# A change to a kernel

A Trainium2 kernel in Tile. Each change is traced through the code before it is run; then its result is given, and at the end why.

## The inputs

From the reference program:

~~~python
D_MODEL = 1024
BATCH = 1
SEQ = 1024
DEPTH = 1
HEAD_DIM = 64
N_HEADS_NA = 8
N_HEADS_DIL = 8
N_HEADS = N_HEADS_NA + N_HEADS_DIL
D_NA = N_HEADS_NA * HEAD_DIM
D_DIL = N_HEADS_DIL * HEAD_DIM
D_MIX = D_NA + D_DIL
D_FF = 2816
GRID_W = 64
NA_KH = 8
NA_KW = 16
NA_COL_BLOCK = 16
NA_COL_SPAN = 32
DIL_PATTERNS = ((128, 1), (512, 4), (2048, 16))
DIL_QBLOCK = 128
T5_BUCKETS = 32
T5_MAX_DIST = 1024
NORM_EPS = 1e-6
MASK_VALUE = -1e30
kernel_name = 'hybrid_na_dilated_macaron_layer'
_drawn_inputs = setup_inputs
def setup_inputs(seed: int = 0) -> dict:
    key = jax.random.key(seed)
    ks = jax.random.split(key, 20)
    def nrm(k, shape, scale):
        return jax.random.normal(k, shape, jnp.float32) * scale
    def gain(k, shape):
        return 1.0 + 0.05 * jax.random.normal(k, shape, jnp.float32)
    return {
        'x': nrm(ks[0], (BATCH, SEQ, D_MODEL), 1.0),
        'ffn1_pre_g': gain(ks[1], (DEPTH, D_MODEL)),
        'ffn1_w_gate': nrm(ks[2], (DEPTH, D_MODEL, D_FF), D_MODEL ** -0.5),
        'ffn1_w_up': nrm(ks[3], (DEPTH, D_MODEL, D_FF), D_MODEL ** -0.5),
        'ffn1_w_down': nrm(ks[4], (DEPTH, D_FF, D_MODEL), D_FF ** -0.5),
        'ffn1_post_g': gain(ks[5], (DEPTH, D_MODEL)),
        'mix_pre_g': gain(ks[6], (DEPTH, D_MODEL)),
        'w_qkv': nrm(ks[7], (DEPTH, D_MODEL, 3 * D_MIX), D_MODEL ** -0.5),
        'na_rel_bias': nrm(ks[8], (DEPTH, N_HEADS_NA, 2 * NA_KH - 1, 2 * NA_KW - 1), 0.5),
        't5_rel_bias': nrm(ks[9], (N_HEADS_DIL, T5_BUCKETS), 0.5),
        'na_out_g': gain(ks[10], (DEPTH, D_NA)),
        'dil_out_g': gain(ks[11], (DEPTH, D_DIL)),
        'w_out': nrm(ks[12], (DEPTH, D_MIX, D_MODEL), D_MIX ** -0.5),
        'mix_post_g': gain(ks[13], (DEPTH, D_MODEL)),
        'ffn2_pre_g': gain(ks[14], (DEPTH, D_MODEL)),
        'ffn2_w_gate': nrm(ks[15], (DEPTH, D_MODEL, D_FF), D_MODEL ** -0.5),
        'ffn2_w_up': nrm(ks[16], (DEPTH, D_MODEL, D_FF), D_MODEL ** -0.5),
        'ffn2_w_down': nrm(ks[17], (DEPTH, D_FF, D_MODEL), D_FF ** -0.5),
        'ffn2_post_g': gain(ks[18], (DEPTH, D_MODEL)),
    }
def setup_inputs(seed=0):
    import zlib
    import numpy as np
    out = dict(_drawn_inputs(seed))
    spreads = {}
    factors = {'ffn2_post_g': 3.675}
    for name, (base, spread) in spreads.items():
        noise = np.random.default_rng([zlib.crc32(name.encode()), seed]).standard_normal(out[name].shape)
        drawn = base * np.exp(spread * noise) if base else spread * noise
        out[name] = jnp.asarray(drawn.astype(out[name].dtype))
    for name, factor in factors.items():
        out[name] = (out[name] * factor).astype(out[name].dtype)
    return out
~~~

## The kernel

This version passes the check below. Parts that the changes do not touch are left out, as marked.

~~~python
from collections import deque
from contextlib import ExitStack
import numpy as np
import concourse.bass as bass
import concourse.tile as tile
from concourse import mybir
from concourse.masks import make_identity
F32 = mybir.dt.float32
F32R = mybir.dt.float32r
I32 = mybir.dt.int32
AF = mybir.ActivationFunctionType
ALU = mybir.AluOpType
PSUM = bass.MemoryType.PSUM
SEQ, D, DFF = 1024, 1024, 2816
P, T = 128, 512
KD = D // P
PARTS = ((0, 12), (12, 22))
EPS = 1e-6
NEG = -1e30
NP = 4
RW = 132
QK_ORDER = (4, 5, 6, 7, 0, 1, 2, 3)
class Ctx:
    def __init__(self, tc):
        self.tc, self.nc = tc, tc.nc
        self.todo = deque()
        self.late = deque()
    def tick(self, n=1):
        for _ in range(min(n, len(self.todo))):
            self.todo.popleft()()
    def flush(self):
        self.tick(len(self.todo))
    def after(self, task, depth=2):
        self.late.append(task)
        while len(self.late) > depth:
            self.late.popleft()()
class Weights:
    AHEAD = 2
    def __init__(self, c, srcs):
        self.c, self.srcs, self.ready = c, deque(srcs), deque()
    def fetch(self):
        c, nc = self.c, self.c.nc
        raw = c.wp.tile([P, 1024], F32, tag="raw", name="wraw")
        nc.sync.dma_start(raw, self.srcs.popleft())
        hi = c.wp.tile([P, 1024], F32R, tag="hi", name="whi")
        nc.scalar.copy(hi, raw)
        lo = c.wp.tile([P, 1024], F32R, tag="lo", name="wlo")
        nc.vector.tensor_sub(lo, raw, hi.bitcast(F32))
        self.ready.append((hi, lo))
    def next(self):
        while self.srcs and len(self.ready) <= self.AHEAD:
            self.fetch()
        return self.ready.popleft()
def down_srcs(wd):
    for _ in range(2):
        for f0, f1 in PARTS:
            yield from nat_srcs(wd, f0 // 2, f1 // 2)
def nat_srcs(w, i0, i1):
    for g in range(2):
        for i in range(i0, i1):
            yield w[g, i]
def qkv_srcs(wqk, wv):
    for _ in range(2):
        yield from nat_srcs(wv, 0, KD // 2)
        for p in QK_ORDER:
            yield wqk[p]
            yield wqk[8 + p]
def rstd_of(c, ss, n, scale):
    nc = c.nc
    v, y, e = [c.small.tile([P, 1], F32, tag=t, name=t) for t in ("v", "y", "e")]
    if ss.shape[1] == 2:
        nc.vector.tensor_add(v, ss[:, 0:1], ss[:, 1:2])
        ss = v
    nc.vector.tensor_scalar(v, ss, 1.0 / n, EPS, op0=ALU.mult, op1=ALU.add)
    nc.vector.tensor_scalar(y.bitcast(I32), v.bitcast(I32), 1, None, op0=ALU.logical_shift_right)
    nc.vector.tensor_scalar(y.bitcast(I32), y.bitcast(I32), -1.0, float(0x5F3759DF), op0=ALU.mult, op1=ALU.add)
    for i in range(3):
        nc.vector.scalar_tensor_tensor(e, y, v, y, op0=ALU.mult, op1=ALU.mult)
        s = scale if i == 2 else 1.0
        nc.vector.tensor_scalar(e, e, -0.5 * s, 1.5 * s, op0=ALU.mult, op1=ALU.add)
        nc.vector.tensor_mul(y, y, e)
    return y
def sumsq(c, x, ss):
    junk = c.xp.tile([P, D], F32, tag="xn", name="junk")
    c.nc.scalar.activation(junk[:, :x.shape[-1]], x, AF.Square, accum_out=ss)
def transpose_in(c, x, hi, lo, tag="tr", pool=None):
    nc = c.nc
    ps = (pool or c.pst).tile([P, 4, P], F32, tag=tag, name="trp")
    for j in range(4):
        nc.tensor.transpose(ps[:, j, :], x[:, j * P:(j + 1) * P], c.ident)
    nc.scalar.copy(hi, ps)
    nc.vector.tensor_sub(lo, ps, hi.bitcast(F32))
def prep_tile(c, x, t, gain, xhi, xlo):
    ss = c.small.tile([P, 1], F32, tag="ss", name="ss")
    sumsq(c, x, ss)
    r = rstd_of(c, ss, D, 1.0)
    xn = c.xp.tile([P, D], F32, tag="xn", name="xn")
    c.nc.vector.scalar_tensor_tensor(xn, x, r, gain, op0=ALU.mult, op1=ALU.mult)
    cols = slice(t * P, (t + 1) * P)
    for q in range(2):
        k = slice(4 * q, 4 * q + 4)
        transpose_in(c, xn[:, q * T:(q + 1) * T], xhi[:, k, cols], xlo[:, k, cols])
def load_gain(c, g):
    t = c.xp.tile([P, D], F32, tag="gain", name="gain")
    c.nc.gpsimd.dma_start(t, g.broadcast_to([P, D]))
    return t
def mm3(c, out, ahi, alo, bhi, blo, start, stop, resumed=False):
    mm = c.nc.tensor.matmul
    mm(out, ahi, bhi, start=start, stop=False, skip_group_check=resumed)
    mm(out, ahi, blo, start=False, stop=False, skip_group_check=resumed)
    mm(out, alo, bhi, start=False, stop=stop, skip_group_check=resumed)
def gemm_t(c, xhi, xlo):
    hi, lo = c.w.next()
    ps = c.psm.tile([P, T], F32, tag="mm", name="mmp")
    for k in range(KD):
        sl = slice(k * P, (k + 1) * P)
        mm3(c, ps, hi[:, sl], lo[:, sl], xhi[:, k, :], xlo[:, k, :], k == 0, k == KD - 1)
    return ps
def gemm_nat(c, lhs, sink):
    n = len(lhs)
    for dmh in range(2):
        acc = [c.psm.tile([P, T], F32, tag="mm", name="accp") for _ in range(4)]
        def mms(t, k, w):
            (ghi, glo), (hi, lo) = lhs[k], w
            sl, ws = slice(t * P, (t + 1) * P), slice(k % 2 * T, k % 2 * T + T)
            mm3(c, acc[t], ghi[:, sl], glo[:, sl], hi[:, ws], lo[:, ws], k == 0, k == n - 1)
        for i in range(n // 2 - 2):
            w = c.w.next()
            for k in (2 * i, 2 * i + 1):
                for t in range(4):
                    mms(t, k, w)
            c.tick()
        last = [(k, w) for k0 in (n - 4, n - 2) for w in [c.w.next()] for k in (k0, k0 + 1)]
        for t in range(4):
            for k, w in last:
                mms(t, k, w)
            sink(t, dmh, acc[t])
            if t % 2:
                c.tick()
class Products:
    ORDER = ("B11", "B21", "B22", "T1", "T3", "T2", "T4")
    def __init__(self, c, xa, xb):
        self.c, self.xa, self.xb, self.ops = c, xa, xb, {}
    def operand(self, name, xs, col):
        c, nc = self.c, self.c.nc
        op = (self.xa if name in self.ORDER[:2] else self.xb).tile([P, 4, 2, T], F32R, tag="k", name="xo")
        self.ops[name] = [op[:, k] for k in range(4)]
        for k in range(4):
            o = op[:, k]
            ps = c.pst.tile([P, 4, P], F32, tag="tr", name="trp")
            for t in range(4):
                nc.tensor.transpose(ps[:, t, :], xs[:, t, col + k * P:col + (k + 1) * P], c.ident)
            ps = ps.rearrange("p a b -> p (a b)")
            nc.scalar.copy(o[:, 0], ps)
            nc.vector.tensor_sub(o[:, 1], ps, o[:, 0].bitcast(F32))
    def first(self, a):
        self.operand("B11", a, 0)
        self.operand("B21", a, T)
    def rest(self, a, b):
        nc = self.c.nc
        a1, a2, b1, b2 = a[:, :, :T], a[:, :, T:], b[:, :, :T], b[:, :, T:]
        self.operand("B22", b, T)
        nc.vector.tensor_sub(a1, b1, a1)
        self.operand("T1", a, 0)
        nc.gpsimd.tensor_sub(b1, b2, b1)
        nc.vector.tensor_sub(b2, b2, a1)
        self.operand("T2", b, T)
        nc.vector.tensor_sub(a2, a2, b2)
        self.operand("T3", b, 0)
        self.operand("T4", a, T)
    def weights(self, src):
        c, nc = self.c, self.c.nc
        r = []
        for f in range(2):
            t = c.gw.tile([P, 2, T], F32, tag="raw", name="graw", bufs=4)
            nc.sync.dma_start(t.rearrange("p a b -> p (a b)"), src[f])
            r.append(t)
        (a11, a12), (a21, a22) = [(t[:, 0], t[:, 1]) for t in r]
        def split(x):
            o = c.gw.tile([P, 2, T], F32R, tag="op", name="wop", bufs=8)
            nc.scalar.copy(o[:, 0], x)
            nc.vector.tensor_sub(o[:, 1], x, o[:, 0].bitcast(F32))
            return o
        yield split(a11)
        yield split(a12)
        s = [c.gw.tile([P, 2, T], F32, tag="s", name="s", bufs=2) for _ in range(2)]
        s1, s2, s3, s4 = s[0][:, 0], s[0][:, 1], s[1][:, 0], s[1][:, 1]
        nc.gpsimd.tensor_add(s1, a21, a22)
        nc.gpsimd.tensor_sub(s2, s1, a11)
        yield split(s2)
        nc.gpsimd.tensor_sub(s3, a11, a21)
        yield split(s3)
        yield split(s1)
        nc.vector.tensor_sub(s4, a12, s2)
        yield split(s4)
        yield split(a22)
    def product(self, w, name, bank, start):
        for k, x in enumerate(self.ops[name]):
            sl = slice(k * P, (k + 1) * P)
            mm3(self.c, bank, w[:, 0, sl], w[:, 1, sl], x[:, 0], x[:, 1], start and k == 0, k == 3, not start)
    def matrix(self, src, tmp, out):
        c, nc = self.c, self.c.nc
        ws = self.weights(src)
        a, b, d = tmp
        def bank():
            return c.psm.tile([P, T], F32, tag="mm", name="mmp")
        x = bank()
        self.product(next(ws), "B11", x, True)
        nc.scalar.copy(a, x)
        yield
        y = bank()
        self.product(next(ws), "B21", y, True)
        out(0, 0, y, a)
        yield
        self.product(next(ws), "T2", x, False)
        nc.scalar.copy(b, x)
        yield
        z = bank()
        self.product(next(ws), "T3", z, True)
        yield
        self.product(next(ws), "T1", x, False)
        nc.scalar.copy(d, x)
        out(1, 1, z, d)
        yield
        self.product(next(ws), "B22", x, False)
        out(0, 1, x, None)
        yield
        self.product(next(ws), "T4", z, False)
        out(1, 0, z, b)
        yield
def gate_up(c, pr, wg, wu, gd):
    nc = c.nc
    def matrices():
        for p in range(DFF // (2 * P)):
            t = c.kp.tile([P, 8, T], F32, tag="k", name="g")
            g = [t[:, 2 * i:2 * i + 2] for i in range(2)]
            tmp = [t[:, i] for i in range(4, 8)]
            def gate(i, j, ps, sb, g=g):
                if sb is None:
                    nc.scalar.activation(g[i][:, j], ps, AF.Silu)
                    return
                nc.vector.tensor_add(g[i][:, j], ps, sb)
                nc.scalar.activation(g[i][:, j], g[i][:, j], AF.Silu)
            def up(i, j, ps, sb, g=g, p=p):
                if sb is not None:
                    nc.vector.tensor_add(sb, ps, sb)
                    nc.gpsimd.tensor_mul(g[i][:, j], g[i][:, j], sb)
                else:
                    nc.vector.tensor_mul(g[i][:, j], g[i][:, j], ps)
                if (i, j) in ((0, 1), (1, 0)):
                    nc.sync.dma_start(gd[2 * p + i], g[i])
            yield pr.matrix(wg[p], tmp[0:3], gate)
            yield pr.matrix(wu[p], (tmp[3], tmp[0], tmp[2]), up)
    prev = None
    for m in matrices():
        next(m)
        if prev:
            next(prev)
        next(m)
        if prev:
            next(prev)
        for _ in range(3):
            next(m)
        prev = m
    next(prev)
    next(prev)
def down_half(c, h, gd, gain, finish):
    nc = c.nc
    hs = c.kp.tile([P, 4, D], F32, tag="k", name="hs")
    ss = [c.small.tile([P, 2], F32, tag=f"fss{t}", name="fss") for t in range(4)]
    for pi, (f0, f1) in enumerate(PARTS):
        g = []
        for f in range(f0, f1):
            if (f - f0) % 4 == 0:
                g4 = c.kp.tile([P, 4, 2, T], F32R, tag="k", name="g4")
            raw = c.gr.tile([P, T], F32, tag="gr", name="gr")
            nc.gpsimd.dma_start(raw, gd[f][:, h])
            ghl = g4[:, (f - f0) % 4]
            nc.scalar.copy(ghl[:, 0], raw)
            nc.vector.tensor_sub(ghl[:, 1], raw, ghl[:, 0].bitcast(F32))
            g.append((ghl[:, 0], ghl[:, 1]))
        def sink(t, dmh, ps):
            o = hs[:, t, dmh * T:(dmh + 1) * T]
            if pi == 0:
                nc.scalar.copy(o, ps)
            else:
                nc.vector.tensor_add(o, ps, o)
                sumsq(c, o, ss[t][:, dmh:dmh + 1])
                nc.gpsimd.tensor_mul(o, o, gain[:, dmh * T:(dmh + 1) * T])
        gemm_nat(c, g, sink)
    for t in range(4):
        finish(t, hs[:, t, :], ss[t])
def bias_consts():
    d = np.arange(-255, 256)
    def bucket(rel):
        n = np.abs(rel)
        large = 8 + (np.log(np.maximum(n, 1) / 8.0) / np.log(128.0) * 8).astype(np.int64)
        large = np.minimum(large, 15)
        return np.where(rel > 0, 16, 0) + np.where(n < 8, n, large)
    onehot = np.zeros((32, 1022), np.float32)
    onehot[bucket(d), np.arange(511)] = 1.0
    onehot[bucket(4 * d), 511 + np.arange(511)] = 1.0
    lncount = np.empty((1, 1022), np.float32)
    lncount[0, :511] = np.where(np.abs(d) <= 64, 0.0, NEG)
    cnt = (np.abs(d) <= 64).astype(np.int64) + (d % 4 == 0)
    lncount[0, 511:] = np.where(cnt > 0, np.log(np.maximum(cnt, 1)), NEG)
    c = np.arange(P) % 8
    e = np.arange(8)
    m = np.zeros((P, 16, 3, 8), np.float32)
    m[:, :, 0] = np.where(e[None] >= c[:, None], 0.0, NEG)[:, None]
    m[:, :, 2] = np.where(e[None] < c[:, None], 0.0, NEG)[:, None]
    return onehot, lncount, m.reshape(P, 384)
def build_bias(c, rel, t5, onehot, lncount):
    nc = c.nc
    stk = c.dr.tile([8, 8, 15, 24], F32, name="stk")
    t5t = c.small.tile([32, 8], F32, tag="t5", name="t5t", bufs=1)
    nc.gpsimd.dma_start(t5t, t5.rearrange("h b -> b h"))
    for i in range(2):
        oh = c.xp.tile([P, D], F32, tag="xn", name="oh")
        cols = slice(511 * i, 511 * i + 511)
        nc.gpsimd.dma_start(oh[:32, :511], onehot[:, cols])
        lc = c.xp.tile([P, D], F32, tag="xn", name="lc")
        nc.gpsimd.dma_start(lc[:8, :511], lncount[:, cols].broadcast_to([8, 511]))
        ps = c.pst.tile([P, 4, P], F32, tag="tr", name="tabp").rearrange("p a b -> p (a b)")
        nc.tensor.matmul(ps[:8, :511], t5t, oh[:32, :511], start=True, stop=True)
        nc.vector.tensor_add(lc[:8, :511], ps[:8, :511], lc[:8, :511])
        g = c.gab[i]
        dst = bass.AP(tensor=g.tensor, offset=g.offset, ap=[[P * 640, 8], [641, P], [1, 511]])
        nc.gpsimd.dma_start(dst, lc[:8, :511].unsqueeze(1).broadcast_to([8, P, 511]))
    neg = c.xp.tile([P, D], F32, tag="xn", name="neg")
    nc.gpsimd.memset(neg[:, :384], NEG)
    nc.gpsimd.dma_start(c.nb.rearrange("h p r e -> p h (r e)"), neg[:, :384].unsqueeze(1).broadcast_to([P, 8, 384]))
    for cc in range(8):
        nc.gpsimd.dma_start(stk[cc], rel[:, :, 7 - cc:31 - cc])
    for r in range(16):
        r0 = min(max(r - 4, 0), 8)
        nc.gpsimd.dma_start(c.nb[:, r * 8:r * 8 + 8, r0:r0 + 8, :].rearrange("h c r e -> c h (r e)"),
                            stk[:, :, r0 - r + 7:r0 - r + 15, :].rearrange("c h r e -> c h (r e)"))
def qkv_half(c, h, xhi, xlo):
    nc = c.nc
    def sink(t, g, ps):
        vt = c.ev.tile([P, T], F32, tag="vt", name="vt")
        nc.scalar.copy(vt, ps)
        nc.gpsimd.dma_start(c.v[g][h * T + t * P:h * T + (t + 1) * P, :], vt)
    gemm_nat(c, [(xhi[:, k, :], xlo[:, k, :]) for k in range(KD)], sink)
    for p in QK_ORDER:
        for kind in range(2):
            ps = gemm_t(c, xhi, xlo)
            e = c.ev.tile([P, 2, T], F32R, tag="qk", name="qk")
            strip = kind == 0 and p < NP
            if kind == 0:
                sc = c.ev.tile([P, T], F32, tag="qs", name="qs")
                if strip:
                    nc.scalar.activation(sc.rearrange("p (s r c) -> p r s c", r=8, s=8),
                                         ps.rearrange("p (r s c) -> p r s c", r=8, s=8), AF.Copy, scale=0.125)
                else:
                    nc.scalar.activation(sc, ps, AF.Copy, scale=0.125)
            else:
                sc = ps
            nc.scalar.copy(e[:, 0], sc)
            nc.vector.tensor_sub(e[:, 1], sc, e[:, 0].bitcast(F32))
            d = c.qk[p][kind]
            for j in range(2):
                if strip:
                    dst = d[j].rearrange("p (s r c) -> p s (r c)", s=8, r=16)[:, :, h * 64:h * 64 + 64]
                    nc.gpsimd.dma_start(dst, e[:, j].bitcast(F32).rearrange("p (s x) -> p s x", s=8))
                else:
                    nc.gpsimd.dma_start(d[j, :, h * T:(h + 1) * T], e[:, j].bitcast(F32))
            c.tick()
def load_stack(c, p, hd):
    nc = c.nc
    st = c.kp.tile([P, 3, SEQ], F32R, tag="k", name="st")
    rows = slice(hd * 64, hd * 64 + 64)
    q, k = c.qk[p]
    for u in range(2):
        dst = slice(u * 64, u * 64 + 64)
        nc.gpsimd.dma_start(st[dst, 0, :], q[u, rows, :])
        nc.gpsimd.dma_start(st[dst, 1:3, :], k[:, rows, :].rearrange("j p n -> p j n"))
    return st
def softmax_rows(c, ps, bias, s, ex, pout, neg, den):
    c.nc.vector.tensor_tensor_reduce(out=s, in0=ps, in1=bias, scale=-1.0, scalar=3e38,
                                     op0=ALU.add, op1=ALU.min, accum_out=neg)
    c.nc.scalar.activation(pout, ex, AF.Exp, bias=neg, scale=-1.0, accum_out=den)
def transpose_blocks(c, src, n, eng):
    nc = c.nc
    ps = c.pspt.tile([P, 4, P], F32, tag="pt", name="ptp")
    for j in range(n):
        nc.tensor.transpose(ps[:, j, :], src[:, j * P:(j + 1) * P], c.ident)
    pt = c.ptp.tile([P, 4, P], F32, tag="pt", name="pt")
    (nc.scalar.copy if eng else nc.vector.tensor_copy)(pt[:, :n], ps[:, :n])
    return pt
class DilPair:
    def __init__(self, c, p, og):
        self.c, self.p, self.pi, self.og = c, p, p - NP, og
        nc, pi = c.nc, self.pi
        self.va = c.op.tile([P, 11, P], F32, tag="va", name="va")
        self.vb = c.vp.tile([P, 4, 2, P], F32, tag="vb", name="vb")
        v = c.v[1][:, pi * P:(pi + 1) * P]
        nc.sync.dma_start(self.va[:, 0:7], v[64:960, :].rearrange("(u p) f -> p u f", p=P))
        nc.sync.dma_start(self.va[:, 7:9], v[0:256, :].rearrange("(u p) f -> p u f", p=P))
        nc.sync.dma_start(self.va[:, 9:11], v[768:1024, :].rearrange("(u p) f -> p u f", p=P))
        for ci in range(4):
            nc.sync.dma_start(self.vb[:, ci], v.rearrange("(j i c) f -> c i j f", j=2, c=4)[ci])
    def outputs(self):
        c = self.c
        self.oa = c.op.tile([P, 8, P], F32, tag="oa", name="oa")
        self.sa = c.op.tile([P, 8, 4], F32, tag="sa", name="sa")
        self.ob = c.op.tile([P, 8, RW], F32, tag="ob", name="ob")
    def bias(self, hd):
        c, nc = self.c, self.c.nc
        g = c.gp.tile([P, 2, 384], F32, tag="g", name="g")
        for i in range(2):
            nc.sync.dma_start(g[:, i], c.gab[i][2 * self.pi + hd, :, 127:511])
        return g
    def head(self, hd, st, g):
        for part in (1, 0):
            for quad in range(2):
                self.quad(hd, st, g, part, quad)
    def quad(self, hd, st, g, part, quad):
        c, nc = self.c, self.c.nc
        po = []
        for un in range(2):
            ps = c.pss.tile([P, 2, 256], F32, tag="s", name="sp")
            s = c.pp.tile([P, 2, 256], F32, tag="s", name="s")
# ... lines 425 to 446 left out
    def outs(self, hd, part, quad, un, s, po):
        c, nc = self.c, self.c.nc
        if un == 0:
            po.append(c.pso.tile([P, 4, P], F32, tag="o", name="po"))
# ... lines 451 to 468 left out
    def regroup(self):
        c, nc = self.c, self.c.nc
        d = c.ob[self.pi]
        for ci in range(4):
            nc.sync.dma_start(d.rearrange("(j i c) w -> c i j w", j=2, c=4)[ci], self.ob[:, 2 * ci:2 * ci + 2, :])
        self.obn = c.op.tile([P, 8, RW], F32, tag="obn", name="obn")
        nc.sync.dma_start(self.obn, d.rearrange("(b p) w -> p b w", p=P))
        c.todo.append(lambda: None)
        c.todo.append(self.merge)
    def merge(self):
        c, nc, sa, obn = self.c, self.c.nc, self.sa, self.obn
        w = c.op.tile([P, 2, 8, 2], F32, tag="w", name="w")
        mn = c.op.tile([P, 8, 2], F32, tag="mn", name="mn")
# ... lines 482 to 486 left out
        dn = c.op.tile([P, 2, 8, 2], F32, tag="dn", name="dn")
# ... lines 488 to 493 left out
        def bc(i):
            return w[:, i].unsqueeze(3).broadcast_to([P, 8, 2, 64])
        def hv(a):
            return a.rearrange("p b (h f) -> p b h f", h=2)
# ... lines 498 to 501 left out
def na_v(c, p):
    vs = c.vp.tile([P, 8, P], F32, tag="vb", name="vs")
    src = c.v[0][:, p * P:(p + 1) * P].rearrange("(r s c) f -> r c s f", r=16, s=8)
    for r in range(16):
        c.nc.sync.dma_start(vs[r * 8:r * 8 + 8], src[r])
    return vs
def na_bias(c, p, hd):
    nb = c.gp.tile([P, 2, 384], F32, tag="g", name="nb")
    c.nc.sync.dma_start(nb[:, 0], c.nb[2 * p + hd].rearrange("p r e -> p (r e)"))
    c.nc.gpsimd.tensor_add(nb[:, 1], nb[:, 0], c.cmask)
    return nb
def na_head(c, p, hd, og, vs, st, nb, done):
    nc = c.nc
    kv = [st[:, 1 + i].rearrange("p (r w) -> p r w", r=16) for i in range(2)]
    for s in range(8):
        if s % 4 == 0:
            stt = c.at.tile([P, 2, 4], F32, tag="st", name="stt", bufs=3)
# ... lines 519 to 523 left out
        ps = c.pss.tile([P, 512], F32, tag="s", name="sp")
# ... lines 525 to 529 left out
        sb = c.pp.tile([P, 384], F32, tag="s", name="sb")
        pb = c.pp.tile([P, 384], F32, tag="pb", name="pb")
# ... lines 532 to 535 left out
        def outs(s=s, u=u, k0=k0, n=n, pb=pb, stt=stt, po=po):
            if u == 0:
                po.append(c.pso.tile([P, 4, P], F32, tag="o", name="po"))
# ... lines 539 to 543 left out
            rd = c.at.tile([P, 4], F32, tag="rd", name="rd", bufs=3)
# ... lines 545 to 551 left out
def group_norm_tile(c, og, b, gain, k0, strip, ot):
    nc = c.nc
    o = og[:, b, :]
    ss = c.small.tile([P, 1], F32, tag="ss", name="ss")
    junk = c.at.tile([P, 512], F32, tag="junk", name="junk")
    nc.scalar.activation(junk, o, AF.Square, accum_out=ss)
    r = rstd_of(c, ss, 512, 1.0)
    nc.vector.scalar_tensor_tensor(o, o, r, gain, op0=ALU.mult, op1=ALU.mult)
# ... lines 560 to 564 left out
    ps = c.pspt.tile([P, 4, P], F32, tag="pt", name="trp")
# ... lines 566 to 568 left out
        src = ps[:, :, hf * 64:hf * 64 + 64].rearrange("p k (r c) -> p k r c", r=8)
# ... lines 570 to 572 left out
def layer(tc, a, out):
    nc = tc.nc
    c = Ctx(tc)
    with ExitStack() as ctx:
        def pool(name, bufs, stack=ctx, **kw):
            return stack.enter_context(tc.tile_pool(name=name, bufs=bufs, **kw))
        def sub():
            return ctx.enter_context(ExitStack())
        def gemm_psum(stack):
            c.psm = pool("psm", 6, stack, space=PSUM, reuse_waits="tile")
            c.pst = pool("pst", 2, stack, space=PSUM, reuse_waits="tile")
        c.dr = pool("dr", 1, space=bass.MemoryType.DRAM)
        c.base = pool("base", 1)
        c.small = pool("small", 4)
        c.kp = pool("kp", 4)
        c.ident = c.base.tile([P, P], F32, name="ident")
        make_identity(nc, c.ident)
        c.gab = [c.dr.tile([8, P, 640], F32, name=f"gab{i}") for i in range(2)]
        c.nb = c.dr.tile([8, P, 16, 24], F32, name="nb")
        c.qk = [[c.dr.tile([2, P, SEQ], F32, name=f"qk{p}_{k}") for k in range(2)] for p in range(8)]
        c.v = [c.dr.tile([SEQ, 512], F32, name=f"v{g}") for g in range(2)]
        c.ob = [c.dr.tile([SEQ, RW], F32, name=f"ob{g}") for g in range(4)]
        gd = [[c.dr.tile([P, 2, T], F32, name=f"g{i}_{f}") for f in range(DFF // P)] for i in range(2)]
        x1 = [c.dr.tile([P, D], F32, name=f"x1_{t}") for t in range(8)]
        x2 = [c.dr.tile([P, D], F32, name=f"x2_{t}") for t in range(8)]
        x0 = [a["x"][t * P:(t + 1) * P, :] for t in range(8)]
        o = [out[t * P:(t + 1) * P, :] for t in range(8)]
        def srcs():
            yield from down_srcs(a["wd1"])
            yield from qkv_srcs(a["wqk"], a["wv"])
            for _ in range(2):
                yield from nat_srcs(a["wo"], 0, KD // 2)
        def k16():
            return c.kp.tile([P, 4, D], F32, tag="k", name="xn")
        def new_xt():
            return (c.xt.tile([P, KD, T], F32R, tag="xhi", name="xhi"),
                    c.xt.tile([P, KD, T], F32R, tag="xlo", name="xlo"))
        def finisher(h, src, dst, half, emit, later):
            def finish(t, hg, ss):
                def task():
                    x = c.xp.tile([P, D], F32, tag="x", name="x")
                    nc.gpsimd.dma_start(x, src[h * 4 + t])
                    r = rstd_of(c, ss, D, half)
                    nc.vector.scalar_tensor_tensor(x, hg, r, x, op0=ALU.mult, op1=ALU.add)
                    nc.gpsimd.dma_start(dst[h * 4 + t], x)
                    if emit is not None:
                        emit(t, x)
                if later:
                    c.todo.append(task)
                else:
                    task()
            return finish
        def normed(xn, x, gain):
            ss = c.small.tile([P, 1], F32, tag="ss", name="ss")
            if xn is x:
                junk = c.gw.tile([P, 2, T], F32, tag="s", name="junk", bufs=2).rearrange("p a b -> p (a b)")
            else:
                junk = xn
            nc.scalar.activation(junk, x, AF.Square, accum_out=ss)
            r = rstd_of(c, ss, D, 1.0)
            nc.vector.scalar_tensor_tensor(xn, x, r, gain, op0=ALU.mult, op1=ALU.mult)
        s2 = sub()
        with ExitStack() as s:
            gemm_psum(s)
            c.gw = pool("gw", 1, s, side="right")
            xb = pool("xb", 5, s)
            g1 = c.gw.tile([P, D], F32, tag="gain", name="gain")
            nc.gpsimd.dma_start(g1, a["ffn1_pre_g"].broadcast_to([P, D]))
            pr = Products(c, c.kp, xb)
            xs = []
            for h in range(2):
                xs.append(k16())
                for t in range(4):
                    x = xs[h][:, t, :]
                    (nc.sync if t % 2 else nc.scalar).dma_start(x, x0[h * 4 + t])
                    normed(x, x, g1)
                if h == 0:
                    pr.first(xs[0])
            pr.rest(*xs)
            gate_up(c, pr, a["wg1"], a["wu1"], gd[0])
        s1 = sub()
        gemm_psum(s1)
        c.wp = pool("wp", 3, s2, side="right", reuse_waits="tile")
        c.w = Weights(c, srcs())
        c.xp = pool("xp", 2, s1, side="right", reuse_waits="tile")
        c.xt = pool("xt", 2, s1, reuse_waits="tile")
        p1, g2 = load_gain(c, a["ffn1_post_g"]), load_gain(c, a["mix_pre_g"])
        c.todo.append(lambda: build_bias(c, a["na_rel_bias"], a["t5_rel_bias"], a["onehot"], a["lncount"]))
        mt = []
        with tc.tile_pool(name="gr", bufs=2, side="right", reuse_waits="tile") as c.gr:
            for h in range(2):
                mt.append(new_xt())
                down_half(c, h, gd[0], p1, finisher(h, x0, x1, 0.5, lambda t, x, h=h: prep_tile(c, x, t, g2, *mt[h]), True))
        with tc.tile_pool(name="ev", bufs=2, reuse_waits="tile") as c.ev:
            qkv_half(c, 0, *mt[0])
            c.flush()
            qkv_half(c, 1, *mt[1])
        s1.close()
        s3, s4 = sub(), sub()
        og = [c.kp.tile([P, 8, 512], F32, tag="k", name="og") for g in range(2)]
        for n, b in (("vp", 2), ("gp", 2), ("at", 1), ("pp", 4), ("ptp", 4)):
            setattr(c, n, pool(n, b, s4, side="right", reuse_waits="tile"))
        for n, b in (("pss", 3), ("pspt", 3), ("pso", 2)):
            setattr(c, n, pool(n, b, s4, space=PSUM, reuse_waits="tile"))
        def group_gain(name):
            t = c.at.tile([P, 512], F32, tag="gn", name="gn")
            nc.sync.dma_start(t, a[name].broadcast_to([P, 512]))
            return t
        c.cmask = c.at.tile([P, 384], F32, tag="cmask", name="cmask", bufs=1)
        nc.sync.dma_start(c.cmask, a["cmask"])
        heads = [(p, hd) for p in QK_ORDER for hd in range(2)]
        pairs, loaded = {}, deque()
        def load_head():
            if not heads:
                return
            p, hd = heads.pop(0)
            st = load_stack(c, p, hd)
            if hd == 0:
                pairs[p] = DilPair(c, p, og[1]) if p >= NP else na_v(c, p)
            loaded.append((pairs[p], st, pairs[p].bias(hd) if p >= NP else na_bias(c, p, hd)))
        def next_head():
            load_head()
            return loaded.popleft()
        with tc.tile_pool(name="op", bufs=2, reuse_waits="tile") as c.op:
            load_head()
            for p in range(NP, 2 * NP):
                for hd in range(2):
                    d, st, g = next_head()
                    if hd == 0:
                        d.outputs()
                    d.head(hd, st, g)
            vs, st, nb = next_head()
            na_head(c, 0, 0, og[0], vs, st, nb, lambda q: None)
            while c.late:
                c.late.popleft()()
            c.flush()
        s5 = sub()
        c.xt = pool("xt2", 2, s5, reuse_waits="tile")
        ot = [new_xt() for _ in range(2)]
        gn = [None, group_gain("dil_out_g")]
        for b in range(8):
            c.todo.append(lambda b=b: group_norm_tile(c, og[1], b, gn[1], 4, False, ot))
        def last(quad):
            c.flush()
            if gn[0] is None:
                gn[0] = group_gain("na_out_g")
            for b in range(4 * quad, 4 * quad + 4):
                c.todo.append(lambda b=b: group_norm_tile(c, og[0], b, gn[0], 0, True, ot))
        for p in range(NP):
            for hd in range(2):
                if p or hd:
                    vs, st, nb = next_head()
                    na_head(c, p, hd, og[0], vs, st, nb, last if (p, hd) == (NP - 1, 1) else lambda q: None)
        while c.late:
            c.late.popleft()()
        c.flush()
        s4.close()
        s6 = sub()
        gemm_psum(s6)
        c.xp = pool("xp2", 2, s5, reuse_waits="tile")
        p2, g3 = load_gain(c, a["mix_post_g"]), load_gain(c, a["ffn2_pre_g"])
        xs = []
        for h in range(2):
            xs.append(k16())
            hs, ss = [None] * 4, [c.small.tile([P, 2], F32, tag=f"fss{t}", name="fss") for t in range(4)]
            def sink(t, dmh, ps):
                if dmh == 0:
                    hs[t] = c.xp.tile([P, D], F32, tag="hs", name="hs", bufs=4)
                cols = slice(dmh * T, (dmh + 1) * T)
                sumsq(c, ps, ss[t][:, dmh:dmh + 1])
                nc.vector.tensor_mul(hs[t][:, cols], ps, p2[:, cols])
            gemm_nat(c, [(ot[h][0][:, k, :], ot[h][1][:, k, :]) for k in (4, 5, 6, 7, 0, 1, 2, 3)], sink)
            finish = finisher(h, x1, x2, 1.0, lambda t, x, h=h: normed(xs[h][:, t, :], x, g3), True)
            for t in range(4):
                finish(t, hs[t], ss[t])
            if h == 0:
                pr = Products(c, c.kp, None)
                c.todo.append(lambda: pr.first(xs[0]))
        c.flush()
        s6.close()
        s5.close()
        s2.close()
        with ExitStack() as s:
            gemm_psum(s)
            c.gw = pool("gw2", 1, s, side="right", reuse_waits="tile")
            pr.xb = pool("xb2", 5, s, reuse_waits="tile")
            pr.rest(*xs)
            gate_up(c, pr, a["wg2"], a["wu2"], gd[1])
        gemm_psum(ctx)
        c.wp = pool("wp2", 3, side="right", reuse_waits="tile")
        c.w = Weights(c, down_srcs(a["wd2"]))
        c.xp = pool("xp3", 2, side="right", reuse_waits="tile")
        c.gr = pool("gr2", 2, side="right", reuse_waits="tile")
        p3 = load_gain(c, a["ffn2_post_g"])
        for h in range(2):
            down_half(c, h, gd[1], p3, finisher(h, x2, o, 0.5, None, h == 0))
def _cols(w):
    return np.ascontiguousarray(w.reshape(-1, P, w.shape[1] // P, P).transpose(2, 1, 0, 3).reshape(-1, P, w.shape[0]))
def _rows(w):
    return np.ascontiguousarray(w.reshape(-1, 2, P, 2, T).transpose(3, 0, 2, 1, 4).reshape(2, -1, P, 2 * T))
def kernel(**inputs):
# ... lines 774 to 777 left out
    for f in ("1", "2"):
        arrays[f"wg{f}"] = _cols(x[f"ffn{f}_w_gate"][0]).reshape(-1, 2, P, D)
        arrays[f"wu{f}"] = _cols(x[f"ffn{f}_w_up"][0]).reshape(-1, 2, P, D)
        arrays[f"wd{f}"] = _rows(x[f"ffn{f}_w_down"][0])
    arrays["wqk"] = _cols(x["w_qkv"][0][:, :2 * D])
    arrays["wv"] = _rows(x["w_qkv"][0][:, 2 * D:])
    wo = x["w_out"][0]
    arrays["wo"] = _rows(np.concatenate([wo[D // 2:], wo[:D // 2]]))
    for n in ("ffn1_pre_g", "ffn1_post_g", "mix_pre_g", "na_out_g", "dil_out_g", "mix_post_g",
              "ffn2_pre_g", "ffn2_post_g"):
        arrays[n] = x[n]
    arrays["na_rel_bias"] = x["na_rel_bias"][0]
# ... lines 790 to 793 left out
    for n, v in arrays.items():
        feed[f"in_{n}_dram"] = np.ascontiguousarray(v)
        args[n] = nc.dram_tensor(f"in_{n}_dram", v.shape, mybir.dt.from_np(v.dtype), kind="ExternalInput").ap()
    out = nc.dram_tensor("out_0_dram", (SEQ, D), F32, kind="ExternalOutput").ap()
# ... lines 798 to 802 left out
~~~

## The check

Each version is built for the chip and then run in the instruction-level simulator with its race detector on. The run must end, and the outputs must be finite and agree with the reference within bounds. A version can fail by a data race, a semaphore race, a deadlock, NaN or inf, wrong values, a read of memory that it has not written, or a refusal by the build. The simulator fills memory that was never written with NaN and refuses most reads of bytes that still belong to an earlier tile. Tile gives a tile its slot at its first write; tiles of one tag take their slots in the order in which the code first writes them, while other ready work may be reordered; a deadlock over slots is found when the kernel is built.

## Change 1, to the kernel above

~~~diff
--- before.py
+++ after.py
@@ -67,15 +67,17 @@
             yield wqk[8 + p]
 def rstd_of(c, ss, n, scale):
     nc = c.nc
-    v, y, e = [c.small.tile([P, 1], F32, tag=t, name=t) for t in ("v", "y", "e")]
-    if ss.shape[1] == 2:
-        nc.vector.tensor_add(v, ss[:, 0:1], ss[:, 1:2])
-        ss = v
+    w = ss.shape[1]
+    v, y, e = [c.small.tile([P, 4], F32, tag=t, name=t)[:, :w] for t in ("v", "y", "e")]
     nc.vector.tensor_scalar(v, ss, 1.0 / n, EPS, op0=ALU.mult, op1=ALU.add)
     nc.vector.tensor_scalar(y.bitcast(I32), v.bitcast(I32), 1, None, op0=ALU.logical_shift_right)
     nc.vector.tensor_scalar(y.bitcast(I32), y.bitcast(I32), -1.0, float(0x5F3759DF), op0=ALU.mult, op1=ALU.add)
     for i in range(3):
-        nc.vector.scalar_tensor_tensor(e, y, v, y, op0=ALU.mult, op1=ALU.mult)
+        if w == 1:
+            nc.vector.scalar_tensor_tensor(e, y, v, y, op0=ALU.mult, op1=ALU.mult)
+        else:
+            nc.vector.tensor_mul(e, y, y)
+            nc.vector.tensor_mul(e, e, v)
         s = scale if i == 2 else 1.0
         nc.vector.tensor_scalar(e, e, -0.5 * s, 1.5 * s, op0=ALU.mult, op1=ALU.add)
         nc.vector.tensor_mul(y, y, e)
@@ -90,19 +92,24 @@
         nc.tensor.transpose(ps[:, j, :], x[:, j * P:(j + 1) * P], c.ident)
     nc.scalar.copy(hi, ps)
     nc.vector.tensor_sub(lo, ps, hi.bitcast(F32))
-def prep_tile(c, x, t, gain, xhi, xlo):
-    ss = c.small.tile([P, 1], F32, tag="ss", name="ss")
-    sumsq(c, x, ss)
+def norm_pair(c, xs, outs, gain, junks=None):
+    ss = c.small.tile([P, 2], F32, tag="ss", name="ss")
+    for i in range(2):
+        c.nc.scalar.activation((junks or outs)[i], xs[i], AF.Square, accum_out=ss[:, i:i + 1])
     r = rstd_of(c, ss, D, 1.0)
-    xn = c.xp.tile([P, D], F32, tag="xn", name="xn")
-    c.nc.vector.scalar_tensor_tensor(xn, x, r, gain, op0=ALU.mult, op1=ALU.mult)
-    cols = slice(t * P, (t + 1) * P)
-    for q in range(2):
-        k = slice(4 * q, 4 * q + 4)
-        transpose_in(c, xn[:, q * T:(q + 1) * T], xhi[:, k, cols], xlo[:, k, cols])
+    for i in range(2):
+        c.nc.vector.scalar_tensor_tensor(outs[i], xs[i], r[:, i:i + 1], gain, op0=ALU.mult, op1=ALU.mult)
+def prep_pair(c, xs, t, gain, xhi, xlo):
+    xn = [c.xp.tile([P, D], F32, tag="xn", name="xn") for _ in range(2)]
+    norm_pair(c, xs, xn, gain)
+    for i in range(2):
+        cols = slice((t + i) * P, (t + i + 1) * P)
+        for q in range(2):
+            k = slice(4 * q, 4 * q + 4)
+            transpose_in(c, xn[i][:, q * T:(q + 1) * T], xhi[:, k, cols], xlo[:, k, cols])
 def load_gain(c, g):
     t = c.xp.tile([P, D], F32, tag="gain", name="gain")
-    c.nc.gpsimd.dma_start(t, g.broadcast_to([P, D]))
+    c.nc.sync.dma_start(t, g.broadcast_to([P, D]))
     return t
 def mm3(c, out, ahi, alo, bhi, blo, start, stop, resumed=False):
     mm = c.nc.tensor.matmul
@@ -177,7 +184,7 @@
             r.append(t)
         (a11, a12), (a21, a22) = [(t[:, 0], t[:, 1]) for t in r]
         def split(x):
-            o = c.gw.tile([P, 2, T], F32R, tag="op", name="wop", bufs=8)
+            o = c.gw.tile([P, 2, T], F32R, tag="op", name="wop", bufs=5)
             nc.scalar.copy(o[:, 0], x)
             nc.vector.tensor_sub(o[:, 1], x, o[:, 0].bitcast(F32))
             return o
@@ -228,11 +235,11 @@
         self.product(next(ws), "T4", z, False)
         out(1, 0, z, b)
         yield
-def gate_up(c, pr, wg, wu, gd):
+def gate_up(c, pr, wg, wu, gd, rest):
     nc = c.nc
     def matrices():
         for p in range(DFF // (2 * P)):
-            t = c.kp.tile([P, 8, T], F32, tag="k", name="g")
+            t = (c.kp if p else pr.xb).tile([P, 8, T], F32, tag="k", name="g")
             g = [t[:, 2 * i:2 * i + 2] for i in range(2)]
             tmp = [t[:, i] for i in range(4, 8)]
             def gate(i, j, ps, sb, g=g):
@@ -251,12 +258,21 @@
                     nc.sync.dma_start(gd[2 * p + i], g[i])
             yield pr.matrix(wg[p], tmp[0:3], gate)
             yield pr.matrix(wu[p], (tmp[3], tmp[0], tmp[2]), up)
+    ms = matrices()
+    early = [next(ms), next(ms)]
+    for m in early:
+        next(m)
+        next(m)
+    rest()
     prev = None
-    for m in matrices():
-        next(m)
+    for m in early + list(ms):
+        started = m in early
+        if not started:
+            next(m)
         if prev:
             next(prev)
-        next(m)
+        if not started:
+            next(m)
         if prev:
             next(prev)
         for _ in range(3):
@@ -264,10 +280,10 @@
         prev = m
     next(prev)
     next(prev)
-def down_half(c, h, gd, gain, finish):
+def down_half(c, h, gd, gains, finish):
     nc = c.nc
     hs = c.kp.tile([P, 4, D], F32, tag="k", name="hs")
-    ss = [c.small.tile([P, 2], F32, tag=f"fss{t}", name="fss") for t in range(4)]
+    ss = c.small.tile([P, 2, 4], F32, tag="fss", name="fss")
     for pi, (f0, f1) in enumerate(PARTS):
         g = []
         for f in range(f0, f1):
@@ -285,11 +301,11 @@
                 nc.scalar.copy(o, ps)
             else:
                 nc.vector.tensor_add(o, ps, o)
-                sumsq(c, o, ss[t][:, dmh:dmh + 1])
-                nc.gpsimd.tensor_mul(o, o, gain[:, dmh * T:(dmh + 1) * T])
+                sumsq(c, o, ss[:, dmh, t:t + 1])
+                nc.gpsimd.tensor_mul(o, o, gains[0][:, dmh * T:(dmh + 1) * T])
         gemm_nat(c, g, sink)
-    for t in range(4):
-        finish(t, hs[:, t, :], ss[t])
+    for t in (0, 2):
+        finish(t, [hs[:, t + i, :] for i in range(2)], ss[:, :, t:t + 2])
 def bias_consts():
     d = np.arange(-255, 256)
     def bucket(rel):
@@ -336,7 +352,7 @@
         r0 = min(max(r - 4, 0), 8)
         nc.gpsimd.dma_start(c.nb[:, r * 8:r * 8 + 8, r0:r0 + 8, :].rearrange("h c r e -> c h (r e)"),
                             stk[:, :, r0 - r + 7:r0 - r + 15, :].rearrange("c h r e -> c h (r e)"))
-def qkv_half(c, h, xhi, xlo):
+def qkv_half(c, h, xhi, xlo, ready=None):
     nc = c.nc
     def sink(t, g, ps):
         vt = c.ev.tile([P, T], F32, tag="vt", name="vt")
@@ -367,6 +383,8 @@
                 else:
                     nc.gpsimd.dma_start(d[j, :, h * T:(h + 1) * T], e[:, j].bitcast(F32))
             c.tick()
+        if ready and p == QK_ORDER[2]:
+            ready()
 def load_stack(c, p, hd):
     nc = c.nc
     st = c.kp.tile([P, 3, SEQ], F32R, tag="k", name="st")
@@ -607,66 +625,73 @@
         def new_xt():
             return (c.xt.tile([P, KD, T], F32R, tag="xhi", name="xhi"),
                     c.xt.tile([P, KD, T], F32R, tag="xlo", name="xlo"))
-        def finisher(h, src, dst, half, emit, later):
+        def finisher(h, src, dst, half, emit, later, eng=nc.gpsimd):
             def finish(t, hg, ss):
                 def task():
-                    x = c.xp.tile([P, D], F32, tag="x", name="x")
-                    nc.gpsimd.dma_start(x, src[h * 4 + t])
-                    r = rstd_of(c, ss, D, half)
-                    nc.vector.scalar_tensor_tensor(x, hg, r, x, op0=ALU.mult, op1=ALU.add)
-                    nc.gpsimd.dma_start(dst[h * 4 + t], x)
+                    xs = []
+                    for i in range(2):
+                        xs.append(c.xp.tile([P, D], F32, tag="x", name="x"))
+                        nc.gpsimd.dma_start(xs[i], src[h * 4 + t + i])
+                    s = c.small.tile([P, 2], F32, tag="s2", name="s2")
+                    nc.vector.tensor_add(s, ss[:, 0], ss[:, 1])
+                    r = rstd_of(c, s, D, half)
+                    for i in range(2):
+                        nc.vector.scalar_tensor_tensor(xs[i], hg[i], r[:, i:i + 1], xs[i], op0=ALU.mult, op1=ALU.add)
+                        eng.dma_start(dst[h * 4 + t + i], xs[i])
                     if emit is not None:
-                        emit(t, x)
+                        emit(t, xs)
                 if later:
                     c.todo.append(task)
                 else:
                     task()
             return finish
-        def normed(xn, x, gain):
-            ss = c.small.tile([P, 1], F32, tag="ss", name="ss")
-            if xn is x:
-                junk = c.gw.tile([P, 2, T], F32, tag="s", name="junk", bufs=2).rearrange("p a b -> p (a b)")
-            else:
-                junk = xn
-            nc.scalar.activation(junk, x, AF.Square, accum_out=ss)
-            r = rstd_of(c, ss, D, 1.0)
-            nc.vector.scalar_tensor_tensor(xn, x, r, gain, op0=ALU.mult, op1=ALU.mult)
         s2 = sub()
         with ExitStack() as s:
             gemm_psum(s)
             c.gw = pool("gw", 1, s, side="right")
-            xb = pool("xb", 5, s)
-            g1 = c.gw.tile([P, D], F32, tag="gain", name="gain")
-            nc.gpsimd.dma_start(g1, a["ffn1_pre_g"].broadcast_to([P, D]))
+            xb = pool("xb", 6, s)
+            g1 = c.gw.tile([P, D], F32, tag="op", name="gain", bufs=5)
             pr = Products(c, c.kp, xb)
             xs = []
-            for h in range(2):
+            def normed(h):
                 xs.append(k16())
                 for t in range(4):
-                    x = xs[h][:, t, :]
-                    (nc.sync if t % 2 else nc.scalar).dma_start(x, x0[h * 4 + t])
-                    normed(x, x, g1)
-                if h == 0:
-                    pr.first(xs[0])
-            pr.rest(*xs)
-            gate_up(c, pr, a["wg1"], a["wu1"], gd[0])
+                    (nc.sync if t % 2 else nc.scalar).dma_start(xs[h][:, t, :], x0[h * 4 + t])
+                    if h + t == 0:
+                        nc.sync.dma_start(g1, a["ffn1_pre_g"].broadcast_to([P, D]))
+                for t in (0, 2):
+                    x = [xs[h][:, t + i, :] for i in range(2)]
+                    junk = [c.gw.tile([P, D], F32, tag="s", name="junk", bufs=2) for _ in range(2)]
+                    norm_pair(c, x, x, g1, junk)
+            def rest():
+                normed(1)
+                pr.rest(*xs)
+            normed(0)
+            pr.first(xs[0])
+            gate_up(c, pr, a["wg1"], a["wu1"], gd[0], rest)
         s1 = sub()
         gemm_psum(s1)
         c.wp = pool("wp", 3, s2, side="right", reuse_waits="tile")
         c.w = Weights(c, srcs())
         c.xp = pool("xp", 2, s1, side="right", reuse_waits="tile")
         c.xt = pool("xt", 2, s1, reuse_waits="tile")
-        p1, g2 = load_gain(c, a["ffn1_post_g"]), load_gain(c, a["mix_pre_g"])
+        gains = []
+        c.todo.append(lambda: gains.extend(load_gain(c, a[n]) for n in ("ffn1_post_g", "mix_pre_g")))
         c.todo.append(lambda: build_bias(c, a["na_rel_bias"], a["t5_rel_bias"], a["onehot"], a["lncount"]))
         mt = []
         with tc.tile_pool(name="gr", bufs=2, side="right", reuse_waits="tile") as c.gr:
             for h in range(2):
                 mt.append(new_xt())
-                down_half(c, h, gd[0], p1, finisher(h, x0, x1, 0.5, lambda t, x, h=h: prep_tile(c, x, t, g2, *mt[h]), True))
+                down_half(c, h, gd[0], gains, finisher(
+                    h, x0, x1, 0.5, lambda t, x, h=h: prep_pair(c, x, t, gains[1], *mt[h]), True))
         with tc.tile_pool(name="ev", bufs=2, reuse_waits="tile") as c.ev:
             qkv_half(c, 0, *mt[0])
             c.flush()
-            qkv_half(c, 1, *mt[1])
+            stacks = {}
+            def ready():
+                for hd in range(2):
+                    stacks[NP, hd] = load_stack(c, NP, hd)
+            qkv_half(c, 1, *mt[1], ready)
         s1.close()
         s3, s4 = sub(), sub()
         og = [c.kp.tile([P, 8, 512], F32, tag="k", name="og") for g in range(2)]
@@ -686,7 +711,7 @@
             if not heads:
                 return
             p, hd = heads.pop(0)
-            st = load_stack(c, p, hd)
+            st = stacks.get((p, hd)) or load_stack(c, p, hd)
             if hd == 0:
                 pairs[p] = DilPair(c, p, og[1]) if p >= NP else na_v(c, p)
             loaded.append((pairs[p], st, pairs[p].bias(hd) if p >= NP else na_bias(c, p, hd)))
@@ -734,38 +759,39 @@
         xs = []
         for h in range(2):
             xs.append(k16())
-            hs, ss = [None] * 4, [c.small.tile([P, 2], F32, tag=f"fss{t}", name="fss") for t in range(4)]
+            hs, ss = [None] * 4, c.small.tile([P, 2, 4], F32, tag="fss", name="fss")
             def sink(t, dmh, ps):
                 if dmh == 0:
                     hs[t] = c.xp.tile([P, D], F32, tag="hs", name="hs", bufs=4)
                 cols = slice(dmh * T, (dmh + 1) * T)
-                sumsq(c, ps, ss[t][:, dmh:dmh + 1])
+                sumsq(c, ps, ss[:, dmh, t:t + 1])
                 nc.vector.tensor_mul(hs[t][:, cols], ps, p2[:, cols])
             gemm_nat(c, [(ot[h][0][:, k, :], ot[h][1][:, k, :]) for k in (4, 5, 6, 7, 0, 1, 2, 3)], sink)
-            finish = finisher(h, x1, x2, 1.0, lambda t, x, h=h: normed(xs[h][:, t, :], x, g3), True)
-            for t in range(4):
-                finish(t, hs[t], ss[t])
+            finish = finisher(h, x1, x2, 1.0, lambda t, x, h=h: norm_pair(
+                c, x, [xs[h][:, t + i, :] for i in range(2)], g3), True)
+            for t in (0, 2):
+                finish(t, hs[t:t + 2], ss[:, :, t:t + 2])
             if h == 0:
                 pr = Products(c, c.kp, None)
                 c.todo.append(lambda: pr.first(xs[0]))
+        s6.close()
         c.flush()
-        s6.close()
         s5.close()
         s2.close()
         with ExitStack() as s:
             gemm_psum(s)
             c.gw = pool("gw2", 1, s, side="right", reuse_waits="tile")
-            pr.xb = pool("xb2", 5, s, reuse_waits="tile")
-            pr.rest(*xs)
-            gate_up(c, pr, a["wg2"], a["wu2"], gd[1])
+            pr.xb = pool("xb2", 6, s, reuse_waits="tile")
+            gate_up(c, pr, a["wg2"], a["wu2"], gd[1], lambda: pr.rest(*xs))
         gemm_psum(ctx)
         c.wp = pool("wp2", 3, side="right", reuse_waits="tile")
         c.w = Weights(c, down_srcs(a["wd2"]))
-        c.xp = pool("xp3", 2, side="right", reuse_waits="tile")
-        c.gr = pool("gr2", 2, side="right", reuse_waits="tile")
-        p3 = load_gain(c, a["ffn2_post_g"])
+        c.gr = pool("gr2", 4, side="right", reuse_waits="tile")
+        c.xp = pool("xp3", 4, side="right", reuse_waits="tile")
+        gains = []
+        c.todo.append(lambda: gains.append(load_gain(c, a["ffn2_post_g"])))
         for h in range(2):
-            down_half(c, h, gd[1], p3, finisher(h, x2, o, 0.5, None, h == 0))
+            down_half(c, h, gd[1], gains, finisher(h, x2, o, 0.5, None, h == 0, nc.gpsimd if h == 0 else nc.sync))
 def _cols(w):
     return np.ascontiguousarray(w.reshape(-1, P, w.shape[1] // P, P).transpose(2, 1, 0, 3).reshape(-1, P, w.shape[0]))
 def _rows(w):
~~~

### Trace

1. The hunks, in order.
- `rstd_of`: width `w`, tiles `[P, 4]` cut to `[:, :w]` under tags `v`, `y`, `e`; the add of two halves leaves.
- `norm_pair` and `prep_pair` replace `prep_tile`: tag `ss` is `[P, 2]`, two `xn` tiles; `load_gain` moves to `nc.sync`.
- `split`: tag `op` goes from 8 to 5 slots.
- `gate_up`: the tile of p=0 comes from `pr.xb`; two matrices start before `rest()`.
- `down_half`: `gains` list, one `fss` tile `[P, 2, 4]`, finish by pairs.
- `qkv_half`: `ready` callback after p=6.
- `layer`: paired `finisher` with `eng`, `normed(h)`, `xb` 6 slots, `g1` under tag `op`, late gain loads, preloaded `stacks`, `s6.close()` before `c.flush()`, `gr2` 4 and `xp3` 4 slots.

2. `rstd_of` shapes. `group_norm_tile` passes `[P, 1]`, so w=1 and `scalar_tensor_tensor(e, y, v, y, ...)` takes v as a `[P, 1]` scalar. With w=2, v cannot be a per-partition scalar; the branch uses `tensor_mul(e, y, y)` and `tensor_mul(e, e, v)`, which gives the same y·y·v. All operands are fp32 in SBUF. `y.bitcast(I32)` keeps 4-byte elements on the slice. Columns w to 3 are never written; does anyone read them? Every access goes through the `[:, :w]` slice, so no.

3. Sums of squares. `sumsq(c, o, ss[:, dmh, t:t + 1])` writes for dmh 0,1 and t 0..3, all 8 columns, only when pi is 1. `finish` for t=0 gets `ss[:, :, 0:2]`, and the task does `tensor_add(s, ss[:, 0], ss[:, 1])`, shape `[P, 2]`; column i is tile t+i. Then `r[:, i:i + 1]` goes with `hg[i]` and `src[h * 4 + t + i]`. For t=2, columns 2 and 3 match tiles 2 and 3. The mix stage does the same with `hs[t:t + 2]`.

4. `norm_pair` without junks: Square writes `outs[i]`, then the vector op overwrites it from `xs[i]`. In `prep_pair` and the mix stage `outs` differs from `xs`, so the input survives. In the first FFN `outs` is `xs`, and `junk` is passed. Tag `xn` has 2 slots and both are live at once; does a `sumsq` junk in between block? It is allocated before or after the whole task, and both `xn` free once their transposes are done. Tag `x`, 2 slots, holds exactly one pair. The question ends there.

5. Late gains. `gains[0]` is read in the sink at pi=1. Part 0 has n=12, so the `range(n // 2 - 2)` loop ticks 4 times per dmh, and its first tick pops the gain task. In FFN1 that fills both entries, and the second tick runs `build_bias`. `gains[1]` is read by prep tasks, later still. The name `gains` is rebound before FFN2; the FFN1 lambdas have all run by the `c.flush()` after `qkv_half(c, 0, ...)`. In FFN2 the first tick again precedes pi=1.

6. `gate_up` order. `early` holds gate and up of p=0. Two `next` each run B11 and B21, whose operands `pr.first` has made; T2 and the rest come after `rest()`. The loop then skips the two starts: gate takes steps 3–5; on the up trip gate takes 6 and 7, then up takes 3–5. A middle trip m2: m2 step 1, m1 step 6, m2 step 2, m1 step 7, m2 3–5, as before. The last trip leaves two `next(prev)`. `next` is called 7 times per matrix in all.

7. Does the early up spoil gate data? Gate has a, b, d = tmp 0, 1, 2; up has a = `tmp[3]`. Early up writes only `tmp[3]` and multiplies g[0][:, 0], which gate's step 2 already finished with Silu. Up's b = `tmp[0]` is written after gate's step 2 consumed it, and d = `tmp[2]` after gate's step 5. Values hold. `list(ms)` calls `tile()` for p=1..10 at once, but a slot is given at first write, and the closures bind `g=g` and `p=p`.

8. Slots in `gw`. Tag `op`: `g1`, then four early splits, 5 of 5. `rest()` calls `normed(1)`, the last reader of `g1`, before the fifth split asks for a slot; PE products free the others. Tag `raw`: four tiles for two matrices; m2 takes its two after m0's step 7 read a22. Tag `s`: the junks of `normed(1)` come before any s1..s4, since those arise at the third `next`. m1's pair follows m0's step 6 use of s4. No cycle.

9. PSUM. Early takes x0, y0, x1, y1; y tiles free after `out(0, 0, y, a)`. Then z0 joins x0 and x1. Later the peak is x1, z1, x2, y2: four of 6 banks. Each accumulator is its own bank-sized tile, so a resumed product on x finds its bits intact: the Trainium skill's PSUM page says `first_mm` clears only its own 2 KiB bank.

10. Tag `k`. `kp`: xs0, B11, B21, xs1 make 4; p=1's g waits for xs0 or xs1, both done after `rest`. `xb`: g of p=0 plus B22, T1, T2, T3, T4 make 6. In FFN2 `pr.xb` is set before `gate_up`, which reads it for p=0.

11. Space in bytes in FFN1: kp 65536, xb 6·16384 = 98304, gw (4+5+2)·4096 = 45056, ident 512, small at 32-byte slots: v, y, e, ss, s2, fss at 4·32 = 768, t5 32. Total 210208, against about 208 KiB usable by the SBUF page of the Trainium skill. It fits, and the large pools sum as before (80+60 against 96+44 KiB). FFN2's down stage: 64 + 36 + 8 + 48 KiB, well below.

12. `ready()`. It runs in half 1 after p=6; p=4 of both halves is already issued to `c.qk[4]`, so `load_stack(c, NP, hd)` reads written DRAM, with Tile ordering the DMAs. `kp` is free by then: the h=1 `hs` is consumed by the flush. Two stacks plus two `og` make 4, the count the head pipeline already holds. `heads` starts with (4,0), (4,1), so the keys match. `stacks.get(...) or load_stack` needs a tile to be truthy; a false result would merely load again, and the printed lines do not show the class.

13. `s6.close()` before the flush: can `pr.first`, which uses `c.pst`, still be queued? At the end of h=0 the queue is two finish tasks and `pr.first`. h=1 has n=8: per dmh 2 loop ticks and 2 in the last block, 8 in all. All three go in dmh=0. Of the on-chip pools, the tasks left use only `xp`, `small`, `kp`. The `hs` slots are safe too: both pair tasks run on the two loop ticks, ahead of the first sink of h=1.

14. Queues. Gain broadcasts on `nc.sync` are plain fp32 copies from DRAM. The final stores by `nc.sync` read `xs[i]` after the vector op under Tile's tracking. Lines left out of `group_norm_tile`, `merge`, `na_head` are not guessed at.

15. Weighing. No fault was found in shapes, slots, banks or order. The riskiest new access is the early up product on g[0][:, 0] and `tmp[3]`, closed by `(tmp[3], tmp[0], tmp[2])` against `tmp[0:3]`; next is the PSUM close ahead of the flush, closed by the tick count. What remains is a space or slot surprise at build. The forecast is a pass.

Verdict before the run: it passes the check (chance of passing: 85 in 100).

### Result

The version passed the check.

## Why change 1 passed

A near version deadlocked:

~~~text
DeadlockException: Deadlock detected!
Tile graw_721 (needed by I-722, InstDMACopy from kernel.py::183) is waiting for a slot of tag 'raw' of pool 'gw' (bufs=4); all of that tag's slots are held by graw_285, graw_287, graw_324, graw_326.
Tile xn_362 (needed by I-364, InstDMACopy from kernel.py::659) is waiting for a slot of tag 'k' of pool 'kp' (bufs=4); all of that tag's slots are held by g_283, xn_169, xo_225, xo_254.
If the tiles on a line above must be live at the same time, raise bufs= for their tag or give some of them another tag.
  line 824, in kernel: with tile.TileContext(nc) as tc:
~~~

From that version to this one:

~~~diff
--- before.py
+++ after.py
@@ -185,5 +185,5 @@
         (a11, a12), (a21, a22) = [(t[:, 0], t[:, 1]) for t in r]
         def split(x):
-            o = c.gw.tile([P, 2, T], F32R, tag="op", name="wop", bufs=8)
+            o = c.gw.tile([P, 2, T], F32R, tag="op", name="wop", bufs=5)
             nc.scalar.copy(o[:, 0], x)
             nc.vector.tensor_sub(o[:, 1], x, o[:, 0].bitcast(F32))
@@ -240,5 +240,5 @@
     def matrices():
         for p in range(DFF // (2 * P)):
-            t = c.kp.tile([P, 8, T], F32, tag="k", name="g")
+            t = (c.kp if p else pr.xb).tile([P, 8, T], F32, tag="k", name="g")
             g = [t[:, 2 * i:2 * i + 2] for i in range(2)]
             tmp = [t[:, i] for i in range(4, 8)]
@@ -650,6 +650,6 @@
             gemm_psum(s)
             c.gw = pool("gw", 1, s, side="right")
-            xb = pool("xb", 5, s)
-            g1 = c.gw.tile([P, D], F32, tag="gain", name="gain")
+            xb = pool("xb", 6, s)
+            g1 = c.gw.tile([P, D], F32, tag="op", name="gain", bufs=5)
             pr = Products(c, c.kp, xb)
             xs = []
@@ -782,5 +782,5 @@
             gemm_psum(s)
             c.gw = pool("gw2", 1, s, side="right", reuse_waits="tile")
-            pr.xb = pool("xb2", 5, s, reuse_waits="tile")
+            pr.xb = pool("xb2", 6, s, reuse_waits="tile")
             gate_up(c, pr, a["wg2"], a["wu2"], gd[1], lambda: pr.rest(*xs))
         gemm_psum(ctx)
~~~

The riskiest point is `kp`, with four slots of tag `k`, while `gate_up` starts two matrices before `rest()`. By then it holds `xs[0]`, B11 and B21. `rest()` first runs `normed(1)`, which needs a fourth slot for `xs[1]`. None of the three can leave: `pr.rest` still reads `xs[0]`, and every later matrix reads B11 and B21.

The line that keeps it right is `t = (c.kp if p else pr.xb).tile(...)`. In the near version `c.kp.tile` gave the early p=0 tile that fourth slot. The message lists the holders: `g_283, xn_169, xo_225, xo_254`, with `xn_362` waiting (likely `xs[1]`). `g_283` cannot finish until products made from `xs[1]` exist. `graw_721` is the consequence: four `raw` tiles belong to two matrices that cannot end.

The moved tile needs a sixth `xb` slot beside B22, T1, T2, T3 and T4. It costs 16384 bytes. Cutting `op` from 8 to 5 and moving `g1` from its own tag into `op` returns 4 · 4096 = 16384. `g1` plus four early splits fill the five; `normed(1)` releases `g1` before the fifth split.

The deciding rule is in the message: a tile waits while all slots of its tag are held.

On a chip. No chip run of this version is shown, and a pass in the simulator leaves that open.

The trace in hindsight. The forecast was right. Step 10 decided it: `xs0, B11, B21, xs1 make 4` in `kp`, and p=0's `g` with five operands makes 6 in `xb`. Step 8 covers the five `op` slots and the four `raw` tiles, step 11 the space: 210208 bytes of about 208 KiB, recounted. Step 12 left open whether a tile is truthy in `stacks.get(...) or load_stack`; either way the values hold. Step 14 set aside left-out lines. The result settles the build doubts about space and slots. The trace did not say that placing p=0's `g` in `kp` would close a cycle; the near run shows it.

To carry over. When work is started ahead of the code that fills its remaining operands, count per tag every tile the early work keeps alive together with the tiles that later code must still allocate. If they exceed the slots, check whether any holder can finish without the waiting tile.
